# A change to a kernel

A Trainium2 kernel in raw Bass. Each change is traced through the code before it is run; then its result is given, and at the end why.

## The inputs

From the reference program:

~~~python
D_MODEL = 1024
BATCH = 1
SEQ = 512
DEPTH = 2
BLOCK = 128
RET_HEADS = 4
RET_DIM = 128
SB_HEADS = 8
SB_DIM = 64
DIFF_HEADS = 8
DIFF_DIM = 64
REL_BUCKETS = 32
REL_MAX_DIST = 128
D_FF = 2816
CONV_W = 3
ALPHA = (2 * DEPTH) ** 0.25
BETA = (8 * DEPTH) ** -0.25
LN_EPS = 1e-5
ROPE_BASE = 10000.0
RET_W = RET_HEADS * RET_DIM
SB_W = SB_HEADS * SB_DIM
EVEN_IN = 4 * RET_W + 3 * SB_W
EVEN_SPLITS = [RET_W, 2 * RET_W, 3 * RET_W, 4 * RET_W, 4 * RET_W + SB_W, 4 * RET_W + 2 * SB_W]
DIFF_W = DIFF_HEADS * 2 * DIFF_DIM
ODD_IN = 3 * DIFF_W
N_EVEN = (DEPTH + 1) // 2
N_ODD = DEPTH // 2
DEPTH_2 = 1
MEM_LEN = 256
EPS = 1e-6
SSD_INNER = 2 * D_MODEL
SSD_HEAD_DIM = 64
SSD_HEADS = SSD_INNER // SSD_HEAD_DIM
SSD_GROUPS = 4
SSD_HPG = SSD_HEADS // SSD_GROUPS
SSD_STATE = 128
SSD_CONV = 5
SSD_CHUNK = 128
SSD_XBC = SSD_INNER + 2 * SSD_GROUPS * SSD_STATE
ATTN_HEAD_DIM = 64
ATTN_Q_HEADS = D_MODEL // ATTN_HEAD_DIM
ATTN_KV_HEADS = 4
ATTN_WINDOW = 128
ATTN_BLOCK = 128
def setup_inputs(seed=0):
    out = dict(first_inputs(seed))
    for name, value in second_inputs(seed + 1).items():
        if name != "x":
            out[name + "_2"] = value
    return out
def setup_inputs(seed=0):
    import zlib
    import numpy as np
    out = dict(_drawn_inputs(seed))
    spreads = {}
    factors = {'lam_q1': 8.0,
     'lam_q2': 2.918,
     'lam_k2': 4.496,
     'subln_g': 8.0,
     'conv_b': 4.76,
     'norm_mix_g_2': 3.53,
     'conv_b_2': 3.3,
     'ssd_norm_g_2': 5.574,
     'attn_sink_2': 64.0,
     'norm_xattn_g_2': 8.0,
     'norm_mem_g_2': 8.0,
     'norm_ffn_g_2': 4.266,
     'norm_final_g_2': 8.058,
     'd_skip_2': 8.0}
    for name, (base, spread) in spreads.items():
        noise = np.random.default_rng([zlib.crc32(name.encode()), seed]).standard_normal(out[name].shape)
        drawn = base * np.exp(spread * noise) if base else spread * noise
        out[name] = __import__('jax').numpy.asarray(drawn.astype(out[name].dtype))
    for name, factor in factors.items():
        out[name] = (out[name] * factor).astype(out[name].dtype)
    return out
~~~

## The kernel

This version passes the check below. Parts that the changes do not touch are left out, as marked.

~~~python
import math
from contextlib import ExitStack
import numpy as np
import concourse.bass as bass
from concourse import mybir
F32 = mybir.dt.float32
F32R = mybir.dt.float32r
ALU = mybir.AluOpType
ACT = mybir.ActivationFunctionType
AX_X = mybir.AxisListType.X
ds = bass.ds
P = 128
S = 512
CH = S // P
# ... lines 15 to 20 left out
SSD_TILES, GROUPS = 16, 4
# ... lines 22 to 25 left out
RING = 4
BLK = 8
# ... lines 28 to 38 left out
UB, TB = {}, {}
_u = _t = 0
for _name, _tiles, _blocks in STAGES:
    UB[_name], TB[_name] = _u, _t
# ... lines 43 to 63 left out
XH, XL = 0, 8
# ... lines 65 to 74 left out
        first = n.start if isinstance(n, slice) else n
# ... lines 76 to 80 left out
    def at(self, first, offset, lo=0, hi=S):
        if isinstance(offset, int):
            return self[:, first + offset, lo:hi]
        start, _, tensor = next(r for r in self.regions if r[0] <= first < r[0] + r[1])
        return tensor[:, ds(offset + (first - start), 1), lo:hi].rearrange("p a n -> p (a n)")
class Units:
    def __init__(self, base, i=0, per=0):
        self.base, self.i, self.per = base, i, per
    def __add__(self, k):
        return Units(self.base + k, self.i, self.per)
    @property
    def slot(self):
        return self.base % RING
    @property
    def count(self):
        return self.i * self.per + self.base
    @property
    def in_slot(self):
        return self.i * (self.per // RING) + self.base // RING
class Spare:
    def __init__(self, bank, n):
        self.bank, self.in_bank = bank, n
class PsBank:
    def __init__(self, ps, b):
        self.ps, self.b = ps, b
# ... lines 106 to 108 left out
class Tiles:
    def __init__(self, base, i=0, per=0):
        self.base, self.i, self.per = base, i, per
    def __add__(self, k):
        return Tiles(self.base + k, self.i, self.per)
    @property
    def bank(self):
        return self.base % 2
    @property
    def in_bank(self):
        return self.i * (self.per // 2) + self.base // 2
def ffn_stage_numbers(stage):
    return {"up0": 0, "down0": 0, "up1": 1, "down1": 1, "ffn_in": 2, "ffn_out": 2}[stage]
def build(nc, dram, out):
    ctx = ExitStack()
    with ctx:
# ... lines 125 to 128 left out
        A = Slots(place("big", BIG, RES - BIG, F32), place("res_tmp", RES, N_SLOTS - RES, F32))
# ... lines 130 to 136 left out
        acc = [ctx.enter_context(nc.psum_tensor(f"acc{b}", [P, S], F32)) for b in range(2)]
        ps = ctx.enter_context(nc.psum_tensor("ps", [P, 6, S], F32))
# ... lines 139 to 152 left out
        acc_free = [sem(f"acc_free{b}") for b in range(4)]
# ... lines 154 to 200 left out
        def ev(name):
            name = SHARED.get(name, (name, 0))[0]
            if name not in s:
                s[name] = sem(name)
            return s[name]
# ... lines 206 to 210 left out
        def repeat(eng, n, body, peel=0):
            if n - peel > 1:
                with eng.Fori(0, n - peel) as i:
                    body(i)
            else:
                for i in range(n - peel):
                    body(i)
            for i in range(n - peel, n):
                body(i)
        def load_unit(sp, u, wait=True):
# ... lines 221 to 223 left out
            src = dram["stream"][n] if isinstance(n, int) else dram["stream"][ds(n, 1)].rearrange("a p n -> p (a n)")
            sp.dma_start(w_raw[:, u.slot], src).then_inc(landed[u.slot], 16)
        def split_hi(act, u):
            if isinstance(u.count, int) and u.count >= N_UNITS:
                return
            act.wait_ge(landed[u.slot], 16 * (u.in_slot + 1))
            if u.base >= RING:
                act.wait_ge(units_used, (u + (-RING)).count + 1)
            act.activation(w_hi[:, u.slot], w_raw[:, u.slot], ACT.Copy).then_inc(hi_done, 1)
        def split_lo(dve, u):
            if isinstance(u.count, int) and u.count >= N_UNITS:
                return
            dve.wait_ge(hi_done, u.count + 1)
            dve.tensor_tensor(w_lo[:, u.slot], w_raw[:, u.slot], w_hi[:, u.slot].bitcast(F32),
                              ALU.subtract).then_inc(lo_done, 1)
        def product_tile(pe, u, t, hi, lo, blocks=(8,), n=S, ready=None):
# ... lines 240 to 256 left out
        def tile_of(stage, j, i=0):
# ... lines 258 to 307 left out
        def linear_pe(pe, stage, hi, lo, blocks=(8,), n=S, ready=None):
            tiles = dict((a, b) for a, b, _ in STAGES)[stage]
            def body(i, ready=None):
                for j in range(4):
                    product_tile(pe, Units(UB[stage] + j * len(blocks), i, 4 * len(blocks)),
                                 Tiles(TB[stage] + j, i, 4), hi, lo, blocks, n, None if j else ready)
# ... lines 314 to 319 left out
        def tile_done(eng, u, units=1):
            eng.wait_ge(units_used, u.count + units)
        def evacuated(eng, t):
            eng.wait_ge(acc_free[t.bank], t.in_bank + 2)
# ... lines 324 to 355 left out
        def ln_hi_act(act, c, h, b, k):
            act.wait_ge(ev("ln_scaled"), KD * (LN_HALF[c] + h) + k + 1)
            act.activation(AR[:, XH + k, half(h)], A[:, RES + k, half(h)], ACT.Identity,
                           bias=col(b, k)).then_inc(ev("x_hi"), 1)
# ... lines 360 to 491 left out
                def body(i):
                    for j in range(4):
                        u = Units(UB["even_in"] + first + j, i, 4)
                        t = Tiles(TB["even_in"] + first + j, i, 4)
                        tile_done(act, u)
                        act.activation(A.at(BIG, 4 * i + (first + j)), acc[t.bank][:], func,
                                       scale=scale).then_inc(acc_free[t.bank], 1)
                        split_hi(act, u + RING)
# ... lines 500 to 516 left out
            def body(i):
                for j in range(4):
                    split_lo(dve, Units(UB["even_in"] + 8 + j + RING, i, 4))
# ... lines 520 to 534 left out
        LEN = [S - c * P for c in range(CH)]
# ... lines 536 to 577 left out
                def o(h):
                    return A[:, TMP + 6 + h % 2]
# ... lines 580 to 633 left out
        def sb_pe(pe):
# ... lines 635 to 645 left out
            def sums(h):
                pe.wait_ge(ev("sb_sp"), h + 1)
                for c in range(CH):
                    for e in range(c, CH):
                        n = LEN[e]
                        at = OFF[c] + LEN[c] - n
                        mm = pe.matmul(packed(h)[:, at:at + n], tri if e == c else negones,
                                       sb_work(h)[:, OFF[e]:OFF[e] + n], start=False, stop=True,
                                       skip_group_check=True)
                mm.then_inc(ev("sb_arg"), 1)
            def values(h):
# ... lines 657 to 663 left out
                for c in range(CH):
                    mm = pe.matmul(acc[h // 2 % 2][r, c * P:S],
                                   A[:, SV + h // 2, c * P + 64 * (h % 2):c * P + 64 * (h % 2) + 64],
                                   sb_work(h)[:, OFF[c]:OFF[c] + LEN[c]], start=(c == 0), stop=(c == 3),
                                   skip_group_check=True)
# ... lines 669 to 705 left out
        def sb_dve(dve):
            def softplus(h):
# ... lines 708 to 712 left out
                for c in range(CH):
                    d = w[:, OFF[c]:OFF[c] + P]
                    ins = dve.tensor_tensor(d, d, past, ALU.mult)
                ins.then_inc(ev("sb_sp"), 1)
            def mask(h):
                dve.wait_ge(ev("sb_arg"), h + 1)
                for c in range(CH):
                    d = packed(h)[:, OFF[c]:OFF[c] + P]
                    ins = dve.tensor_tensor(d, d, notpast, ALU.add)
# ... lines 722 to 762 left out
        def up_pe(pe, stage):
            c, before = {"up0": (0, "even_out"), "up1": (2, "odd_out")}[stage]
            head_pe(pe, stage, XH, XL, ("x_lo", x_los[stage]), c, before)
        def conv_up_act(act, stage):
            f = ffn_stage_numbers(stage)
            def body(i):
                for q in range(2):
# ... lines 770 to 780 left out
                    act.activation(act_gate, gate, ACT.Silu).then_inc(ev("silu"), 1)
                    act.wait_ge(ev("prod"), n + 1)
                    act.activation(AR.at(GH, 2 * i + q), prod, ACT.Copy).then_inc(ev("g_hi"), 1)
# ... lines 784 to 786 left out
        def conv_up_dve(dve, stage):
            f = ffn_stage_numbers(stage)
            def body(i):
                for q in range(2):
                    up, gate, act_gate, prod = pair_work(q)
                    for m, x in ((0, up), (1, gate)):
# ... lines 793 to 801 left out
                        dve.scalar_tensor_tensor(x[:, 2:S], a[:, 0:S - 2], col(f"cw{f}", tile), x[:, 2:S],
                                                 ALU.mult, ALU.add).then_inc(acc_free[t.bank], 1)
# ... lines 804 to 826 left out
        def down_act(act, stage, c=None, b=None):
# ... lines 828 to 842 left out
            def body(i):
                for j in range(12):
                    split_hi(act, Units(UB[stage] + RING + j, i, 12))
                    if stage == "ffn_out" and j % 3 == 2:
                        n = 4 * i + j // 3
                        evacuated(act, Tiles(TB[stage] + n))
                        square(act, 3, RES, n)
            repeat(act, 2, body, peel=2)
        def down_dve(dve, stage, c=None, g=None, b=None):
# ... lines 852 to 854 left out
            for n in range(KD - TAIL.get(stage, 0)):
# ... lines 856 to 864 left out
                dve.scalar_tensor_tensor(x, x, ALPHA if c is not None else 1.0, acc[t.bank][:],
                                         ALU.mult, ALU.add).then_inc(acc_free[t.bank], 1)
# ... lines 867 to 892 left out
        def bias_act(act):
            act.wait_ge(ev("bias_row"), 1)
            act.activation(two_slots(BIAS_ROW, slice(0, 8)).rearrange("p (b n) -> p b n", b=2), ps[0:8, 0:2, 0:320],
                           ACT.Copy).then_inc(ev("bias_row_sb"), 1)
            act.wait_ge(ev("lam_dot"), 1)
            act.activation(small[:, 10:12], ps[:, 2, 0:2], ACT.Exp).then_inc(ev("lam_exp"), 1)
# ... lines 899 to 911 left out
        def copy_tiles_act(act, stage, first, n, base, scale=1.0):
            def body(i):
                for j in range(4):
                    u = Units(UB[stage] + first + j, i, 4)
                    t = tile_of(stage, first + j, i)
                    tile_done(act, u)
                    act.activation(A.at(base, 4 * i + (first + j)), acc[t.bank][:], ACT.Copy,
                                   scale=scale).then_inc(acc_free[t.bank], 1)
                    split_hi(act, u + RING)
# ... lines 921 to 927 left out
            def body(i):
                for j in range(4):
                    split_lo(dve, Units(UB[stage] + j + RING, i, 4))
# ... lines 931 to 942 left out
        def odd_vt_act(act):
            for n in range(8):
                act.wait_ge(ev("od_vt"), nth("od_vt", n + 1))
                act.activation(A[:, DV + n], ps[:, n % 6], ACT.Copy).then_inc(ev("od_vtok"), 1)
        N_ITEMS = DIFF_H * CH
        ITEM_STAT = 16
        def d_stat(it, k, n=1):
# ... lines 950 to 999 left out
        def diff_act(act):
# ... lines 1001 to 1007 left out
            def turned(it):
# ... lines 1009 to 1012 left out
                act.activation(A[:, TMP + 4 * (h % 2):TMP + 4 * (h % 2) + qt + 1, qt * P:(qt + 1) * P],
                               ps[:, 4 + it % 2, 0:P * (qt + 1)].rearrange("p (c n) -> p c n", n=P),
                               ACT.Copy).then_inc(ev("d_wt"), 1)
# ... lines 1016 to 1020 left out
            def rstd(h):
                q = A[:, DK + h]
                act.wait_ge(ev("d_sum"), h + 1)
                act.activation(q, acc[h % 2][:], ACT.Ln, bias=col("eps"), scale=1.0 / P).then_inc(ev("d_log"), 1)
                act.wait_ge(ev("d_log"), h + 1)
                act.activation(q, q, ACT.Exp, scale=-0.5).then_inc(ev("d_rstd"), 1)
            def y_hi(h):
                act.wait_ge(ev("d_y"), h + 1)
                act.activation(AR[:, DYH + h], A[:, DQ + h], ACT.Copy).then_inc(ev("y_hi"), 1)
# ... lines 1030 to 1091 left out
        def square(act, c, src, k):
            if k >= 2:
                act.wait_ge(ev("sq_sum"), (KD - 1) * c + k - 1)
            act.activation(A[:, TMP + 4 + k % 2], A[:, src + k], ACT.Square).then_inc(ev("rms_sq"), 1)
# ... lines 1096 to 1105 left out
        def rms_rstd_act(act, c):
            act.wait_ge(ev("rms_sum"), nth("rms_sum", c + 1))
            act.activation(ps[:, 2], ps[:, 2], ACT.Ln, bias=col("eps", 1), scale=1.0 / D).then_inc(ev("rms_log"), 1)
            act.wait_ge(ev("rms_log"), nth("rms_log", c + 1))
            act.activation(ps[:, 2], ps[:, 2], ACT.Exp, scale=-0.5).then_inc(ev("rms_rstd"), 1)
        def rms_hi_act(act, c, k):
            act.wait_ge(ev("rms_h"), KD * c + k + 1)
            act.activation(AR[:, XH + k], A[:, TMP + k], ACT.Copy).then_inc(ev("h_hi"), 1)
# ... lines 1114 to 1176 left out
        def mem_rstd_act(act):
# ... lines 1178 to 1180 left out
            act.activation(v, v, ACT.Ln, bias=col("eps", 1), scale=1.0 / D).then_inc(ev("mem_log"), 1)
            act.wait_ge(ev("mem_log"), nth("mem_log", 1))
            act.activation(A[:, MEM_SQ, 0:MEM], v, ACT.Exp, scale=-0.5).then_inc(ev("mem_rstd"), 1)
        def mem_hi_act(act):
            act.wait_ge(ev("resid_x"), 4 * KD)
            for k in range(KD):
                act.wait_ge(ev("mem_n"), nth("mem_n", k + 1))
                act.activation(mem_r(MEM_H, k), mem_a(MEM_N, k), ACT.Copy).then_inc(ev("mem_hi"), 1)
# ... lines 1189 to 1200 left out
        def kv_pe(pe, n):
            u, t = Units(UB["xkv"] + n), Tiles(TB["xkv"] + n)
            pe.wait_ge(acc_free[t.bank], t.in_bank + 1)
# ... lines 1204 to 1212 left out
        def kv_act(act, n):
            u, t = Units(UB["xkv"] + n), Tiles(TB["xkv"] + n)
            tile_done(act, u)
            act.activation(mem_a(MEM_KV, n), acc[t.bank][:, 0:MEM], ACT.Copy).then_inc(acc_free[t.bank], 1)
# ... lines 1217 to 1235 left out
        def norms_act(act, b):
# ... lines 1237 to 1242 left out
            act.activation(ps[:, 1], ps[:, 1], ACT.Ln, bias=col("eps"), scale=1.0 / D).then_inc(ev("ln_log"), 1)
            act.wait_ge(ev("ln_log"), LN_HALF[3] + 1)
            act.activation(ps[:, 1], ps[:, 1], ACT.Exp, scale=-0.5).then_inc(ev("ln_rstd"), 1)
            for k in range(KD):
                act.wait_ge(ev("ln_scaled"), KD * LN_HALF[3] + k + 1)
                act.activation(A[:, RES + k], A[:, RES + k], ACT.Identity, bias=col(b, k)).then_inc(ev("ln_x"), 1)
# ... lines 1249 to 1261 left out
        def norms_dve(dve, g, g2):
# ... lines 1263 to 1280 left out
                rms_scale_dve(dve, 0, g2, k)
                if k % 2 == 0 and k:
                    kv_dve(dve, KV_EARLY + k // 2 - 1)
            for n in range(KV_EARLY + KD // 2 - 1, N_KV):
                kv_dve(dve, n)
            tile_done(dve, Units(UB["xkv"] + N_KV - 1))
            for k in range(KD):
                rms_lo_dve(dve, 0, k)
# ... lines 1289 to 1294 stand in the diff
        LENB = [P * (c + 1) for c in range(CH)]
        FORE = [BACK[c] + LENB[c] for c in range(CH)]
        upto = const[:, CONST["upto"]:CONST["upto"] + P]
# ... lines 1298 to 1305 stand in the diff
            product_tile(pe, Units(UB["bcdt"]), Tiles(TB["bcdt"]), XH, XL, ready=("h_lo", nth("h_lo", 0)))
            def body(i):
                for j in range(4):
                    product_tile(pe, Units(UB["bcdt"] + 1 + j, i, 4), Tiles(TB["bcdt"] + 1 + j, i, 4), XH, XL)
            repeat(pe, 2, body)
            pe.wait_ge(ev("s_rdiag"), 1)
            pe.wait_ge(ev("s_logdt"), 1)
            for k, src in enumerate((R_DIAG, DT)):
                for c in range(CH):
                    mm = pe.transpose(ps[:, 4, 256 * k + 64 * c:256 * k + 64 * c + 64],
                                      A[0:64, src, c * P:(c + 1) * P], ident[0:64, 0:64])
            mm.then_inc(ev("s_tab_t"), 1)
        def conv5_act(act, t, m, x):
            act.activation(x, acc[t.bank][:], ACT.Identity, bias=col("cb2", m),
                           scale=col("cw2", m + 48)).then_inc(ev("c5_now"), 1)
        def conv5_dve(dve, t, count, m, x):
            a = acc[t.bank]
            dve.wait_ge(ev("c5_now"), count + 1)
            for n, j in enumerate((0, 1, 3, 4)):
                d = j - 2
                o, i = (x[:, 0:S - d], a[:, d:S]) if d > 0 else (x[:, -d:S], a[:, 0:S + d])
                ins = dve.scalar_tensor_tensor(o, i, col("cw2", m + 24 * j), o, ALU.mult, ALU.add)
                if n < 3:
                    ins.then_inc(ev("c5_tap"), 1)
                    dve.wait_ge(ev("c5_tap"), 3 * count + n + 1)
                else:
                    ins.then_inc(acc_free[t.bank], 1)
        def bcdt_act(act):
# ... lines 1334 to 1339 left out
            act.activation(d, a, ACT.Abs, bias=par[r, PAR["dtb"]:PAR["dtb"] + 1]).then_inc(ev("s_abs"), 1)
            act.wait_ge(ev("s_abs"), 1)
            act.activation(d, d, ACT.Exp, scale=-1.0).then_inc(ev("s_exp"), 1)
            act.wait_ge(ev("s_exp"), 1)
            act.activation(d, d, ACT.Ln, bias=1.0).then_inc(ev("s_log"), 1)
            act.activation(small[r, 40:41], par[r, PAR["alog"]:PAR["alog"] + 1], ACT.Exp).then_inc(ev("s_a"), 1)
# ... lines 1346 to 1348 left out
            def body(i):
                for j in range(4):
                    u = Units(UB["bcdt"] + 1 + j, i, 4)
                    t = Tiles(TB["bcdt"] + 1 + j, i, 4)
                    tile_done(act, u)
                    conv5_act(act, t, 4 * i + j, A.at(BT, 4 * i + j))
                    split_hi(act, u + RING)
            body(0)
            rows = rows_buf(0)
            act.wait_ge(ev("s_rows"), 8)
            for c in range(CH):
                act.activation(A[0:32, R_DIAG, c * P:(c + 1) * P], rows[0:32, FORE[c]:FORE[c] + P], ACT.Copy)
                at = BACK[c] + c * P
                ins = act.activation(A[32:64, R_DIAG, c * P:(c + 1) * P], rows[32:64, at:at + P], ACT.Copy)
            ins.then_inc(ev("s_rdiag"), 1)
            body(1)
            for n in range(2 * CH):
                evacuated(act, Tiles(TB["bcdt"] + 1 + n))
                act.activation(A[:, BT + n], A[:, BT + n], ACT.Silu).then_inc(ev("s_bc"), 1)
# ... lines 1368 to 1370 left out
            for k in range(2):
                h, g = slice(32 * k, 32 * k + 32), slice(32 - 32 * k, 64 - 32 * k)
                act.activation(tab[:, 1, :, g], tab_t[:, 0, :, h], ACT.Copy).then_inc(ev("s_tab1"), 1)
        def bcdt_dve(dve):
# ... lines 1375 to 1380 left out
            dve.tensor_scalar(e, a, par[r, PAR["dtb"]:PAR["dtb"] + 1], 0.0, ALU.add,
                              ALU.max).then_inc(acc_free[t.bank], 1)
# ... lines 1383 to 1390 left out
            rows = rows_buf(0)
            def running_sums(c):
                dve.tensor_tensor_scan(rows[0:32, FORE[c]:FORE[c] + LEN[c]], A[0:32, ONE_ROWS, 0:LEN[c]],
                                       A[0:32, DA, c * P:S], 0.0, ALU.mult, ALU.add).then_inc(ev("s_rows"), 1)
                n = LENB[c]
                dve.tensor_tensor_scan(rows[32:64, BACK[c]:BACK[c] + n][:, ::-1], A[32:64, ONE_ROWS, 0:n],
                                       A[32:64, DA, 0:n][:, ::-1], 0.0, ALU.mult, ALU.add).then_inc(ev("s_rows"), 1)
            dve.wait_ge(ev("s_ones"), 1)
            def body(i):
                for j in range(4):
                    u = Units(UB["bcdt"] + 1 + j, i, 4)
                    t = Tiles(TB["bcdt"] + 1 + j, i, 4)
                    conv5_dve(dve, t, 4 * i + j, 4 * i + j, A.at(BT, 4 * i + j))
                    split_lo(dve, u + RING)
                    if i == 0:
                        running_sums(j)
# ... lines 1407 to 1410 left out
            for k in range(2):
                h, g = slice(32 * k, 32 * k + 32), slice(32 - 32 * k, 64 - 32 * k)
                dve.tensor_tensor(tab[:, 0, :, h], tab_t[:, 1, :, h], tab[:, 1, :, g],
                                  ALU.subtract).then_inc(ev("s_tab"), 1)
        def ssd_rows_dma(pool):
            rows = rows_buf(0)
            pool.wait_ge(ev("s_rows"), 8)
            for c in range(CH):
                for r, at, n in ((slice(0, 32), FORE[c], LEN[c]), (slice(32, 64), BACK[c], LENB[c])):
# ... lines 1420 to 1438 stand in the diff
                    return ps[64 * b:64 * b + 64, j % 2, lo:hi]
# ... lines 1440 to 1449 stand in the diff
                    pe.wait_ge(ev("s_vsq"), 4 * g + (k + 1))
                    mm = pe.matmul(ps[:, 5], ones, A.at(VH, 4 * g + k), start=(k == 0), stop=(k == 3))
                mm.then_inc(ev("s_vsum"), 1)
            def c_times_b(g, first):
                pe.wait_ge(ev("s_bg"), g + 1)
                if first:
                    pe.wait_ge(ev("s_bc"), 2 * CH)
# ... lines 1457 to 1464 stand in the diff
                    for m in range(2):
                        product_tile(pe, Units(UB["ssd"] + 2 * j + m, g, 8), Tiles(TB["ssd"] + 2 * j + m, g, 8), XH, XL)
                    if j == 0:
                        c_times_b(g, first)
                    if j == 1 and not first:
                        square_sum(g + (-1))
# ... lines 1471 to 1484 stand in the diff
            act.wait_ge(ev("s_bc"), 2 * CH)
            act.wait_ge(ev("kv_out"), nth("kv_out", 16))
            def squares(g):
                for k in range(4):
                    act.wait_ge(ev("s_v"), 4 * g + (k + 1))
                    act.activation(A.at(VH, 4 * g + k), A.at(VL, 4 * g + k), ACT.Square).then_inc(ev("s_vsq"), 1)
            def rstd(g):
                act.wait_ge(ev("s_vsum"), g + 1)
                act.activation(ps[:, 5], ps[:, 5], ACT.Ln, bias=col("eps", 1), scale=1.0 / S).then_inc(ev("s_vlog"), 1)
                act.wait_ge(ev("s_vlog"), g + 1)
                act.activation(ps[:, 5], ps[:, 5], ACT.Exp, scale=-0.5).then_inc(ev("s_vrstd"), 1)
            def highs(g):
                for k in range(4):
                    act.wait_ge(ev("s_bc"), 2 * CH)
                    act.wait_ge(ev("s_vn"), 4 * g + (k + 1))
                    act.activation(AR.at(VH, 4 * g + k), A.at(VL, 4 * g + k), ACT.Copy).then_inc(ev("s_vhi"), 1)
# ... lines 1501 to 1507 stand in the diff
                        ins = act.activation(cb_packed[:, BACK[c]:BACK[c] + c * P], t[:, 0:c * P], ACT.Copy)
                    ins.then_inc(ev("s_cb_rest"), 1)
# ... lines 1510 to 1552 stand in the diff
        def ssd_dve(dve):
            dve.wait_ge(ev("s_tab"), 2)
            dve.memset(small[:, 41:42], 0.0).then_inc(ev("s_pv"), 2 * CH)
            dve.memset(small[:, 42:43], 0.0).then_inc(ev("s_w"), 1)
# ... lines 1557 to 1571 stand in the diff
                dve.wait_ge(ev("s_xt"), f + 1)
                dve.scalar_tensor_tensor(v, A[:, XT + j % 2], col("dskip", f), ps[:, j % 2], ALU.mult,
                                         ALU.add).then_inc(ev("s_v0"), 1)
                dve.wait_ge(ev("s_v0"), f + 1)
                dve.tensor_tensor(v, v, A.at(VH, f), ALU.mult).then_inc(ev("s_v"), 1)
            def scaled(g):
                dve.wait_ge(ev("s_vrstd"), g + 1)
                for k in range(4):
                    v = A.at(VL, 4 * g + k)
                    dve.scalar_tensor_tensor(v, v, col("ssd_g", 4 * g + k), ps[:, 5], ALU.mult,
                                             ALU.mult).then_inc(ev("s_vn"), 1)
            def lows(g):
                for k in range(4):
                    f = 4 * g + k
                    dve.wait_ge(ev("s_vhi"), f + 1)
                    dve.tensor_tensor(AR.at(VL, f), A.at(VL, f), AR.at(VH, f).bitcast(F32),
                                      ALU.subtract).then_inc(ev("s_vlo"), 1)
            def table_diagonals(g):
# ... lines 1590 to 1627 stand in the diff
        MIX = 48
        def br_ssd_pe(pe):
            gated_pe(pe, "br_ssd", VH, VL, (8, 8), ("s_vlo", 0))
        def gated_pe(pe, stage, hi, lo, blocks, ready):
# ... lines 1632 to 1638 stand in the diff
                act.wait_ge(ev("s_pv"), 2 * CH * (SSD_TILES + 1))
            per = 1 + len(blocks)
            def body(i):
                for j in range(4):
                    u, t = Units(UB[stage] + per * j, i, 4 * per), Tiles(TB[stage] + 2 * j, i, 8)
                    tile_done(act, u)
                    if 4 * i + j >= 2:
                        evacuated(act, t + (-3))
                        if first:
                            act.wait_ge(ev("mixed"), 4 * i + j - 1)
                    act.activation(A[:, TMP + j % 2], acc[t.bank][:], ACT.Sigmoid).then_inc(acc_free[t.bank], 1)
                    split_hi(act, u + RING)
                    for m in range(1, per):
                        split_hi(act, u + (m + RING))
            for i in range(2):
                body(i)
        def gated_dve(dve, stage, first, blocks):
            per = 1 + len(blocks)
            def body(i):
                for j in range(4):
                    u, t = Units(UB[stage] + per * j, i, 4 * per), Tiles(TB[stage] + 2 * j, i, 8)
                    n = 8 * first + 4 * i + j
                    m = A.at(MIX, 4 * i + j)
                    for k in range(per - 1):
                        split_lo(dve, u + (k + RING))
# ... lines 1664 to 1666 left out
                    if first:
                        dve.tensor_tensor(g, g, acc[(t + 1).bank][:], ALU.mult).then_inc(acc_free[(t + 1).bank], 1)
                        evacuated(dve, t + 1)
                        dve.tensor_tensor(m, m, g, ALU.add).then_inc(ev("mixed"), 1)
                    else:
                        dve.tensor_tensor(m, g, acc[(t + 1).bank][:], ALU.mult).then_inc(acc_free[(t + 1).bank], 1)
# ... lines 1673 to 1680 left out
        def qkv_act(act):
            stage_evacuated(act, "br_ssd")
            def rotated(n):
# ... lines 1684 to 1688 left out
                for r in range(0, P, 64):
                    act.activation(x[r:r + 32], acc[t.bank][r + 32:r + 64], ACT.Copy)
                    ins = act.activation(x[r + 32:r + 64], acc[t.bank][r:r + 32], ACT.Copy)
                ins.then_inc(ev("q_swap"), 1)
# ... lines 1693 to 1695 left out
            for n in (10, 11):
                u, t = Units(UB["qkv"] + n), Tiles(TB["qkv"] + n)
                tile_done(act, u)
                act.activation(A[:, WQ + n], acc[t.bank][:], ACT.Copy).then_inc(acc_free[t.bank], 1)
                split_hi(act, u + RING)
        def qkv_dve(dve):
            dve.wait_ge(ev("tables_in"), 32)
            for n in range(10):
# ... lines 1704 to 1706 left out
                dve.tensor_tensor(y, acc[t.bank][:], A[:, COS2], ALU.mult).then_inc(acc_free[t.bank], 1)
# ... lines 1708 to 1720 left out
        def transpose_act(act, tiles, chunks, done, copied):
            for n, v in enumerate(tiles):
                act.wait_ge(ev(done), nth(done, n + 1))
                act.activation(A[:, v, 0:chunks * P], ps[:, n % 6, 0:chunks * P], ACT.Copy).then_inc(ev(copied), 1)
# ... lines 1725 to 1727 left out
        def w_stat(it, k, n=1):
# ... lines 1729 to 1783 left out
        def win_act(act):
            transpose_act(act, (WV, WV + 1), CH, "wv_t", "wv_tok")
            table_of_exp_and_ln(act)
            def softmax(it):
# ... lines 1788 to 1794 left out
                act.activation(w_stat(it, 6, 2), w_stat(it, 0, 2), ACT.Exp).then_inc(ev("w_exp"), 1)
            def turned(it):
# ... lines 1797 to 1801 left out
                for b in range(2):
                    t = w_turned(f, b) + first
                    act.activation(A[:, t:t + n, qt * P:(qt + 1) * P],
                                   ps[:, 4 + b, 0:n * P].rearrange("p (c n) -> p c n", n=P),
                                   ACT.Copy).then_inc(ev("w_wt"), 1)
            def result(f):
                act.wait_ge(ev("w_o"), nth("w_o", f + 1))
                act.activation(AR[:, WOH + f], acc[f % 2][:], ACT.Copy).then_inc(ev("wo_hi"), 1)
# ... lines 1810 to 1864 left out
        def mix_act(act):
            for k in range(KD):
                act.wait_ge(ev("mixed"), k + 1)
                act.activation(AR[:, MH + k], A[:, MIX + k], ACT.Copy).then_inc(ev("m_hi"), 1)
# ... lines 1869 to 1881 left out
        def residual_dve(dve, stage, c):
            for n in range(KD):
# ... lines 1884 to 1886 left out
                dve.tensor_tensor(x, x, acc[t.bank][:], ALU.add).then_inc(acc_free[t.bank], 1)
# ... lines 1888 to 1938 left out
        def xattn_act(act):
# ... lines 1940 to 1947 left out
            def turned(it):
# ... lines 1949 to 1953 left out
                act.activation(A[:, t:t + MC, qt * P:(qt + 1) * P],
                               ps[:, 4 + it % 2, 0:MEM].rearrange("p (c n) -> p c n", n=P),
                               ACT.Copy).then_inc(ev("x_wt"), 1)
            def result(h, k):
                n = XD * h + k
                act.wait_ge(ev("x_o"), nth("x_o", n + 1))
                act.activation(AR[:, XOH + n], acc[k][:], ACT.Copy).then_inc(ev("xo_hi"), 1)
# ... lines 1961 to 2004 left out
        def ffn_act(act):
            def body(i):
                for q in range(2):
                    gate, _, _, prod = pair_work(q)
                    u, t = Units(UB["ffn_in"] + 2 * q, i, 4), Tiles(TB["ffn_in"] + 2 * q, i, 4)
                    tile_done(act, u)
                    act.activation(gate, acc[t.bank][:], ACT.Silu).then_inc(acc_free[t.bank], 1)
                    split_hi(act, u + RING)
                    split_hi(act, u + (1 + RING))
                    act.wait_ge(ev("prod"), 44 + 2 * i + q + 1)
                    act.activation(AR.at(GH, 2 * i + q), prod, ACT.Copy).then_inc(ev("g_hi"), 1)
            repeat(act, 11, body)
        def ffn_dve(dve):
            def body(i):
                for q in range(2):
# ... lines 2020 to 2025 left out
                    dve.tensor_tensor(prod, gate, acc[(t + 1).bank][:], ALU.mult).then_inc(acc_free[(t + 1).bank], 1)
# ... lines 2027 to 2100 left out
        def _(pool):
# ... lines 2102 to 2123 left out
            pool.wait_ge(ev("s_vlo"), SSD_TILES)
# ... lines 2125 to 2143 left out
        def _(dve):
            for b in range(4):
                dve.memset(small[:, 2 + b:3 + b], 0.0).then_inc(acc_free[b], 1)
# ... lines 2147 to 2151 left out
def unit_stack(w, blocks):
    k, n = w.shape
    t = w.reshape(k // P, P, n // P, P).transpose(2, 1, 0, 3)
    parts, at = [], 0
    for m in blocks:
        part = np.zeros((n // P, P, BLK, P), w.dtype)
        part[:, :, :m] = t[:, :, at:at + m]
        parts.append(part)
        at += m
    return np.stack(parts, 1).reshape(-1, P, BLK * P)
def columns(v):
    return np.asarray(v).reshape(-1, P).T
def interleave(a, b, axis):
    n = a.shape[axis] // P
    a, b = (np.moveaxis(x, axis, 0).reshape(n, P, *np.moveaxis(x, axis, 0).shape[1:]) for x in (a, b))
    return np.moveaxis(np.stack([a, b], 1).reshape(2 * n * P, *a.shape[2:]), 0, axis)
def pairs(w, axis=-1):
    a, b = np.split(w, 2, axis)
    return interleave(a, b, axis % w.ndim)
def stream_arrays(x):
    parts = [
        unit_stack(x["w_in_even"][0], (8,)), unit_stack(x["w_out_even"][0], (8,)),
        unit_stack(pairs(x["w_up"][0]), (8,)), unit_stack(x["w_down"][0], DOWN),
        unit_stack(x["w_in_odd"][0], (8,)), unit_stack(x["w_out_odd"][0], (8,)),
        unit_stack(pairs(x["w_up"][1]), (8,)), unit_stack(x["w_down"][1], DOWN),
        unit_stack(x["w_xattn_kv_2"][0], (8,)),
    ]
    w = x["w_in_2"][0]
    at = np.cumsum([0, 2048, 2048, 1024, 64, 1024, 256, 256, 1024, 1024]).tolist()
    z, xs, bc, dt, q, k, v, g_ssd, g_attn = (w[:, a:b] for a, b in zip(at[:-1], at[1:]))
    heads = np.concatenate([np.arange(64 * h, 64 * h + 64) for h in HEAD_ORDER])
    def with_gates(gate, branch, blocks):
        gate, branch = unit_stack(gate, (8,)), unit_stack(branch, blocks)
# ... lines 2185 to 2191 stand in the diff
        unit_stack(x["w_mix_out_2"][0], (8,)), unit_stack(x["w_xattn_q_2"][0], (8,)),
        unit_stack(x["w_xattn_out_2"][0], (8,)),
        unit_stack(pairs(x["w_ffn_in_2"][0]), (8,)), unit_stack(x["w_ffn_out_2"][0], DOWN),
    ]
    return parts
def par_array(x):
    par = np.zeros((P, N_PAR), np.float32)
    def put(name, a):
        par[:a.shape[0], PAR[name]:PAR[name] + a.shape[1]] = a
    for l in range(2):
# ... lines 2202 to 2204 left out
        put(f"cb{l}", columns(pairs(x["conv_b"][l])))
# ... lines 2206 to 2267 left out
def kernel(**inputs):
# ... lines 2269 to 2280 left out
    dram = {n: nc.dram_tensor(f"in_{n}", a.shape, mybir.dt.from_np(a.dtype), kind="ExternalInput").ap()
            for n, a in arrays.items()}
    for n, shape in (("scratch_bias", [DIFF_H, P, 640]), ("scratch_rows", [32, 2560]), ("scratch_x", [P, KD, S]),
                     ("scratch_kv", [P, KD, S])):
        dram[n] = nc.dram_tensor(n, shape, F32, kind="Internal").ap()
# ... lines 2286 to 2289 left out
~~~

## The check

Each version is built for the chip and then run in the instruction-level simulator with its race detector on. The run must end, and the outputs must be finite and agree with the reference within bounds. A version can fail by a data race, a semaphore race, a deadlock, NaN or inf, wrong values, a read of memory that it has not written, or a refusal by the build. The simulator fills memory that was never written with NaN and refuses most reads of bytes that still belong to an earlier tile. The race detector takes semaphore waits and drains, with what follows from them, as order. Queue order serves between TensorE's matmuls and transposes, except in the row-tile case below; on another engine it does not order a compute instruction's write after an earlier compute instruction's read, whatever the distance. It also counts as data races, when nothing orders them, two engines on one PSUM bank and 32-partition quadrant, reads included; two matmuls from different row tiles of one tiling mode into one bank and quadrant; and two Pool instructions in which different Q7 cores both read or both write the same 16 partitions, the cores being counted from each operand's start partition. A wait on an engine's compute instruction covers its earlier compute instructions. Most reads of SBUF or PSUM bytes last written under another tensor's name are refused, padding included.

## Change 1, to the kernel above

~~~diff
--- before.py
+++ after.py
@@ -1289,6 +1289,7 @@
         BT, CT, CB, TAB, ROWS, BG = 48, 52, 60, 65, 66, 31
         DT, DA, ONE_ROWS, R_DIAG = 56, 57, 58, 59
         XT, XTOK, VH, VL = 56, 58, 16, 32
+        ODD_EARLY, ODD_LATE = (VH + 12, 16), (BT, 4)
         SCR_ROWS, SCR_X, SCR_KV = dram["scratch_rows"], dram["scratch_x"], dram["scratch_kv"]
         N_PAIRS = CH * (S + P)
         BACK = [(S + P) * c for c in range(CH)]
@@ -1298,8 +1299,18 @@
         onward = const[:, CONST["onward"]:CONST["onward"] + P]
         def rows_buf(b):
             return A[:, ROWS + 5 * b:ROWS + 5 * b + 5].rearrange("p b n -> p (b n)")
-        def part(b, c):
-            return rows_buf(b)[:, BACK[c]:BACK[c] + S + P]
+        def both(f, c):
+            if f % 2 == 0 or c >= 2:
+                return A[:, ROWS:ROWS + 10].rearrange("p (b m) n -> p b (m n)", b=2), BACK[c]
+            first, apart = ODD_EARLY if f < 11 else ODD_LATE
+            return A[:, first:first + 2 * apart].rearrange("p (b m) n -> p b (m n)", b=2), BACK[c]
+        def part(f, b, c):
+            rows, at = both(f, c)
+            return rows[:, b, at:at + S + P]
+        def back(f, b, c):
+            return part(f, b, c)[:, 0:LENB[c]]
+        def fore(f, b, c):
+            return part(f, b, c)[:, LENB[c]:S + P]
         cb_packed = A[:, CB:CB + 5].rearrange("p b n -> p (b n)")
         tab = A[:, TAB].rearrange("p (k c h) -> p k c h", k=2, c=CH)
         def bcdt_pe(pe):
@@ -1420,19 +1431,21 @@
                     pool.dma_start(SCR_ROWS[:, at:at + n], rows[r, at:at + n]).then_inc(ev("s_rows_out"), 16)
             pool.wait_ge(ev("s_rows_out"), 2 * CH * 16)
             pool.wait_ge(ev("s_rdiag"), 1)
-            def body(i):
+            for f in range(SSD_TILES):
                 for c in range(CH):
+                    before = f - 1 if c < 2 else f
                     for b in range(2):
-                        pool.wait_ge(ev("s_pv"), 8 * i + (2 * c + b + 1))
-                        src = SCR_ROWS[ds(2 * i + b, 1), BACK[c]:BACK[c] + S + P].to_broadcast([P, S + P])
-                        pool.dma_start(part(b, c), src).then_inc(ev(f"s_row_in{b}{c}"), 16)
-            repeat(pool, SSD_TILES, body)
-        CB_BANK = (3, 4, 5, 2)
+                        if before >= 0:
+                            pool.wait_ge(ev("s_pv"), 8 * before + 2 * c + b + 1)
+                        src = SCR_ROWS[2 * f + b:2 * f + b + 1, BACK[c]:BACK[c] + S + P].to_broadcast([P, S + P])
+                        pool.dma_start(part(f, b, c), src).then_inc(ev(f"s_row_in{b}{c}"), 16)
+        def cb_bank(g, c):
+            return (3, 4, 5, 0 if g else 1)[c]
         def ssd_pe(pe):
             def heads(f, j, first=False):
                 pe.wait_ge(ev("s_xtok"), f + 1)
                 if not first or j >= 2:
-                    pe.wait_ge(ev("s_v0"), f + (-1))
+                    pe.wait_ge(ev("s_v0"), f - 1)
                 def x(b, c):
                     return A[:, XTOK + j % 2, c * P + 64 * b:c * P + 64 * b + 64]
                 def o(b, lo, hi):
@@ -1440,10 +1453,10 @@
                 for c in range(CH):
                     pe.wait_ge(ev("s_w"), 8 * f + (2 * c + 3))
                     for b in range(2):
-                        pe.matmul(o(b, c * P, S), x(b, c), rows_buf(b)[:, FORE[c]:FORE[c] + LEN[c]], start=(c == 0),
-                                  stop=False, skip_group_check=True)
+                        pe.matmul(o(b, c * P, S), x(b, c), fore(f, b, c), start=(c == 0), stop=False,
+                                  skip_group_check=True)
                     for b in range(2):
-                        pe.matmul(o(b, 0, LENB[c]), x(b, c), rows_buf(b)[:, BACK[c]:BACK[c] + LENB[c]],
+                        pe.matmul(o(b, 0, LENB[c]), x(b, c), back(f, b, c),
                                   start=False, stop=(c == 3), skip_group_check=True).then_inc(ev("s_pv"), 1)
             def square_sum(g):
                 for k in range(4):
@@ -1457,8 +1470,8 @@
                     pe.wait_ge(ev("s_tab"), 2)
                 for c in range(CH):
                     if c == 3 and not first:
-                        pe.wait_ge(ev("s_xtok"), 4 * g)
-                    pe.matmul(ps[:, CB_BANK[c]], A[:, BG, c * P:(c + 1) * P], A.at(CT, g), start=True,
+                        pe.wait_ge(ev("s_v0"), 4 * g - 1)
+                    pe.matmul(ps[:, cb_bank(g, c)], A[:, BG, c * P:(c + 1) * P], A.at(CT, g), start=True,
                               stop=True).then_inc(ev("s_cbt"), 1)
             def group(g, first=False):
                 for j in range(4):
@@ -1471,14 +1484,12 @@
                     if j or not first:
                         heads(4 * g + (j - 1), (j - 1) % 4, first)
                     pe.wait_ge(ev("s_xt"), 4 * g + j + 1)
-                    if j == 0:
-                        pe.wait_ge(ev("s_cb_rest"), 4 * g + 4)
                     for c in range(CH):
                         mm = pe.transpose(ps[:, 2, c * P:(c + 1) * P], A[:, XT + j % 2, c * P:(c + 1) * P], ident)
                     mm.then_inc(ev("s_xtt"), 1)
-            group(0, True)
-            with pe.Fori(1, GROUPS) as g:
-                group(g)
+            for g in range(GROUPS):
+                group(g, g == 0)
+            product_tile(pe, Units(UB["br_ssd"]), Tiles(TB["br_ssd"]), XH, XL)
             heads(SSD_TILES - 1, 3)
             square_sum(GROUPS - 1)
         def ssd_act(act):
@@ -1501,7 +1512,7 @@
             def table_rest(g):
                 for c in range(CH):
                     act.wait_ge(ev("s_cb"), 4 * g + c + 1)
-                    t = ps[:, CB_BANK[c]]
+                    t = ps[:, cb_bank(g, c)]
                     if c < 3:
                         ins = act.activation(cb_packed[:, FORE[c] + P:FORE[c] + LEN[c]], t[:, (c + 1) * P:S], ACT.Copy)
                     if c > 0:
@@ -1510,43 +1521,42 @@
             def group(g, first=False):
                 for j in range(4):
                     f = 4 * g + j
-                    uz, tz = Units(UB["ssd"] + 2 * j, g, 8), Tiles(TB["ssd"] + 2 * j, g, 8)
+                    ux, tx = Units(UB["ssd"] + 8 * g + 2 * j), Tiles(TB["ssd"] + 8 * g + 2 * j)
                     if j == 1 and not first:
-                        squares(g + (-1))
-                    if j == 2:
-                        act.activation(A[:, BG], A.at(BT, g + 1), ACT.Copy).then_inc(ev("s_bg"), 1)
-                    tile_done(act, uz + 1)
+                        squares(g - 1)
+                    if j == 2 and g < GROUPS - 1:
+                        act.activation(A[:, BG], A[:, BT + g + 1], ACT.Copy).then_inc(ev("s_bg"), 1)
+                    tile_done(act, ux)
                     x = A[:, XT + j % 2]
                     if not first or j >= 2:
-                        act.wait_ge(ev("s_v0"), f + (-1))
-                    conv5_act(act, tz + 1, 8 + f, x)
-                    act.activation(A.at(VH, f), acc[tz.bank][:], ACT.Silu).then_inc(acc_free[tz.bank], 1)
-                    split_hi(act, uz + RING)
-                    split_hi(act, uz + 1 + RING)
+                        act.wait_ge(ev("s_v0"), f - 1)
+                    conv5_act(act, tx, 8 + f, x)
+                    split_hi(act, ux + RING)
+                    evacuated(act, tx)
+                    act.activation(x, x, ACT.Silu).then_inc(ev("s_xt"), 1)
+                    tile_done(act, ux + 1)
+                    act.activation(A[:, VH + f], acc[(tx + 1).bank][:], ACT.Silu).then_inc(acc_free[(tx + 1).bank], 1)
                     if j == 0:
                         table_rest(g)
-                    evacuated(act, tz + 1)
-                    act.activation(x, x, ACT.Silu).then_inc(ev("s_xt"), 1)
                     if j == 3 and not first:
-                        highs(g + (-1))
-                    act.wait_ge(ev("s_xtt"), f + 1)
-                    act.activation(A[:, XTOK + j % 2], ps[:, 2], ACT.Copy).then_inc(ev("s_xtok"), 1)
+                        highs(g - 1)
                     table_of_exp_and_ln(act)
                     if j == 1 and not first:
-                        rstd(g + (-1))
+                        rstd(g - 1)
                     for c in range(CH):
+                        if c == 2:
+                            act.wait_ge(ev("s_xtt"), f + 1)
+                            act.activation(A[:, XTOK + j % 2], ps[:, 2], ACT.Copy).then_inc(ev("s_xtok"), 1)
+                            split_hi(act, ux + 1 + RING)
                         act.wait_ge(ev("s_cap"), 4 * f + (c + 1))
                         for b in range(2):
-                            w = rows_buf(b)
-                            for k, at, n in ((0, FORE[c], LEN[c]), (1, BACK[c], LENB[c])):
+                            for k, w in ((0, fore(f, b, c)), (1, back(f, b, c))):
                                 head = g * 8 + (2 * j + b + 32 * k)
-                                x = w[:, at:at + n]
-                                ins = act.activation(x, x, ACT.Exp, bias=tab[:, 0, c, ds(head, 1)])
+                                ins = act.activation(w, w, ACT.Exp, bias=tab[:, 0, c, head:head + 1])
                             ins.then_inc(ev("s_e"), 1)
             act.activation(A[:, BG], A[:, BT], ACT.Copy).then_inc(ev("s_bg"), 1)
-            group(0, True)
-            with act.Fori(1, GROUPS) as g:
-                group(g)
+            for g in range(GROUPS):
+                group(g, g == 0)
             squares(GROUPS - 1)
             rstd(GROUPS - 1)
             highs(GROUPS - 1)
@@ -1557,15 +1567,16 @@
             def cap(f, head, c):
                 for b in range(2):
                     dve.wait_ge(ev(f"s_row_in{b}{c}"), 16 * (f + 1))
-                x = A[:, ROWS:ROWS + 10].rearrange("p (b m) n -> p b (m n)", b=2)
-                x = x[:, :, (S + 2 * P) * c:(S + 2 * P) * c + 2 * P].rearrange("p b (k n) -> p b k n", k=2)
+                rows, at = both(f, c)
+                x = rows[:, :, at + c * P:at + c * P + 2 * P].rearrange("p b (k n) -> p b k n", k=2)
                 own = tab[:, 1, c].rearrange("p (k h) -> p h k", k=2)
                 own = own[:, ds(head, 2)].rearrange("p h (k o) -> p h k o", o=1).to_broadcast([P, 2, 2, P])
                 dve.tensor_tensor(x, x, own, ALU.min).then_inc(ev("s_cap"), 1)
-            def times_cb(f, b, c):
-                dve.wait_ge(ev("s_e"), 8 * f + (2 * c + b + 1))
-                w, cb = part(b, c), cb_packed[:, BACK[c]:BACK[c] + S + P]
-                dve.tensor_tensor(w, w, cb, ALU.mult).then_inc(ev("s_w"), 1)
+            def times_cb(f, c):
+                for b in range(2):
+                    dve.wait_ge(ev("s_e"), 8 * f + (2 * c + b + 1))
+                    w, cb = part(f, b, c), cb_packed[:, BACK[c]:BACK[c] + S + P]
+                    dve.tensor_tensor(w, w, cb, ALU.mult).then_inc(ev("s_w"), 1)
             def out(f, j):
                 v = A.at(VL, f)
                 dve.wait_ge(ev("s_pv"), 8 * f + 4 * CH)
@@ -1590,38 +1601,37 @@
                 dve.wait_ge(ev("s_w"), 32 * g + 1)
                 for c in range(CH):
                     dve.wait_ge(ev("s_cbt"), 4 * g + c + 1)
-                    t = ps[:, CB_BANK[c], c * P:(c + 1) * P]
+                    t = ps[:, cb_bank(g, c), c * P:(c + 1) * P]
                     at = BACK[c] + c * P
                     dve.tensor_tensor(cb_packed[:, FORE[c]:FORE[c] + P], t, upto, ALU.mult)
                     dve.tensor_tensor(cb_packed[:, at:at + P], t, onward, ALU.mult).then_inc(ev("s_cb"), 1)
             def group(g, first=False):
                 for j in range(4):
                     f = 4 * g + j
-                    uz, tz = Units(UB["ssd"] + 2 * j, g, 8), Tiles(TB["ssd"] + 2 * j, g, 8)
-                    x = A[:, XT + j % 2]
-                    conv5_dve(dve, tz + 1, f + 8, f + 8, x)
+                    ux, tx = Units(UB["ssd"] + 8 * g + 2 * j), Tiles(TB["ssd"] + 8 * g + 2 * j)
+                    conv5_dve(dve, tx, f + 8, f + 8, A[:, XT + j % 2])
+                    cap(f, g * 8 + 2 * j, 0)
+                    cap(f, g * 8 + 2 * j, 1)
+                    split_lo(dve, ux + RING)
                     if j == 0:
                         table_diagonals(g)
-                    split_lo(dve, uz + RING)
-                    split_lo(dve, uz + 1 + RING)
-                    if j == 2 and not first:
-                        scaled(g + (-1))
-                    if j or not first:
-                        out(4 * g + (j - 1), (j - 1) % 4)
-                    if j == 0:
                         dve.wait_ge(ev("s_cb"), 4 * g + 4)
                         dve.wait_ge(ev("s_cb_rest"), 4 * g + 4)
+                    times_cb(f, 0)
+                    if j or not first:
+                        out(f - 1, (j - 1) % 4)
+                    times_cb(f, 1)
+                    if j == 2 and not first:
+                        scaled(g - 1)
+                    cap(f, g * 8 + 2 * j, 2)
+                    cap(f, g * 8 + 2 * j, 3)
+                    split_lo(dve, ux + 1 + RING)
                     if j == 3 and not first:
-                        lows(g + (-1))
-                    for c in range(CH + 1):
-                        if c < CH:
-                            cap(f, g * 8 + 2 * j, c)
-                        if c:
-                            times_cb(f, 0, c - 1)
-                            times_cb(f, 1, c - 1)
-            group(0, True)
-            with dve.Fori(1, GROUPS) as g:
-                group(g)
+                        lows(g - 1)
+                    times_cb(f, 2)
+                    times_cb(f, 3)
+            for g in range(GROUPS):
+                group(g, g == 0)
             out(SSD_TILES - 1, 3)
             scaled(GROUPS - 1)
             lows(GROUPS - 1)
@@ -1632,7 +1642,8 @@
             per = 1 + len(blocks)
             for j in range(KD):
                 u, t = Units(UB[stage] + per * j), Tiles(TB[stage] + 2 * j)
-                product_tile(pe, u, t, XH, XL)
+                if j or stage != "br_ssd":
+                    product_tile(pe, u, t, XH, XL)
                 product_tile(pe, u + 1, t + 1, hi, lo, blocks, ready=None if j else ready)
         def gated_act(act, stage, first, blocks):
             if not first:
@@ -2185,7 +2196,7 @@
         return np.concatenate([gate[:, None], branch.reshape(8, len(blocks), P, BLK * P)], 1).reshape(-1, P, BLK * P)
     parts += [
         unit_stack(np.concatenate([dt, np.zeros_like(dt), bc], 1), (8,)),
-        unit_stack(interleave(z, xs, 1), (8,)),
+        unit_stack(interleave(xs, z, 1), (8,)),
         with_gates(g_ssd, x["w_branch_ssd_2"][0], (8, 8)),
         unit_stack(np.concatenate([q[:, heads], k, v], 1), (8,)),
         with_gates(g_attn, x["w_branch_attn_2"][0][heads], (8,)),
~~~

### Trace

1. The diff, hunk by hunk.
 - Constants: `ODD_EARLY = (28, 16)` and `ODD_LATE = (48, 4)` are new.
 - Helpers: `both`, `part(f, b, c)`, `back` and `fore` replace `part(b, c)`. Odd tiles with c < 2 leave ROWS.
 - `ssd_rows_dma`: a Python loop over 16 tiles, new `s_pv` thresholds, the same semaphores `s_row_in{b}{c}`. `cb_bank` replaces `CB_BANK`, so c = 3 moves from bank 2 to bank 1 or 0.
 - `ssd_pe`: new operands, `s_v0` wait in `c_times_b`, `s_cb_rest` wait removed, loop unrolled, first `br_ssd` product moved before `heads(15)`.
 - `ssd_act`: x tile before z tile, XTOK copy and second `split_hi` moved between exps c = 1 and c = 2.
 - `ssd_dve`: caps, products, `out`, `scaled` and `lows` reordered.
 - `gated_pe`: skips the moved product. Weights: `interleave(xs, z, 1)`.

2. Addresses. BACK[c] = 640c. For c = 0, 1 an odd early tile covers elements 0..1279 from slot 28 (b = 0) and from slot 44 (b = 1), so slots 28..30 and 44..46. Late tiles cover 48..50 and 52..54. `back` is LENB[c] = 128(c+1) long and `fore` is 640 − LENB[c] = LEN[c], starting at FORE[c]. The cap start `at + c * P` is 768c, the old value. These agree.

3. Do the odd buffers hit live data? Tile 9 is the last early one. `VH + 12` is first written at f = 12, after Activation waited `s_xtt` for tile 11, which follows `heads(9)` on TensorE. `out(12)` is later still. Tile 11 overwrites 48..50 and 52..54: the last BT copy from these is BT + 2 at f = 6, and CT + 2 (slot 54) is read at f = 8. Its load waits `s_pv` ≥ 81, a matmul of `heads(9)`. BT + 3 and CT + 3 are slots 51 and 55, outside. BG is slot 31, outside. Inside the stage the choice closes. Whether slots 28..30 and 44..46 were still a source of the `kv_out` DMAs at f = 1 depends on left-out definitions; nothing rests on that here.

4. Buffer reuse by the loads. `ssd_dve` raises `s_pv` by 8 at once, so `8 * before + 2 * c + b + 1` means that matmul (c, b) of `heads(before - 1)` is done. For c < 2, before = f − 1, hence `heads(f-2)`, the previous user of that parity's buffer. For c ≥ 2 it is `heads(f-1)`. At f = 0 with c < 2 no wait is made, but `s_rows_out` ≥ 128 and `s_rdiag` cover the readers of `rows_buf(0)`. The data addresses are protected against early overwriting.

5. Are the semaphores protected the same way? Loads end in
 `pool.dma_start(part(f, b, c), src).then_inc(ev(f"s_row_in{b}{c}"), 16)`
 and Vector reads after
 `dve.wait_ge(ev(f"s_row_in{b}{c}"), 16 * (f + 1))`.
 The name has b and c but no parity. By hand for b = c = 0:
 - f = 0: before = −1, no wait, DMA into ROWS issued, +16 on `s_row_in00`.
 - f = 0, c = 2 and 3: the waits are `s_pv` ≥ 5..8, all met by the Vector memset's +8.
 - f = 1: before = 0, wait `s_pv` ≥ 1, met by the same memset. DMA into slot 28 issued, +16 on `s_row_in00`.
 Nothing between the two issues waits for the first DMA. The memset follows `s_tab`, not `s_row_in00`. Both can be in flight on one semaphore, while `cap(0, 0, 0)` waits for 16.

6. Could another chain complete the first load first? The only printed consumer of `s_row_in00` is `cap`, and the loads for f = 1 need no `cap(0, ...)`: `s_pv` from real matmuls is first needed at f = 1, c = 2 (≥ 13, `heads(0)` c = 2). So the chain is absent at f = 0/1. Middle trip f = 6: the load into ROWS needs `heads(4)` c = 0, and the load for f = 7 needs `s_pv` ≥ 49, `heads(5)` c = 0, with the Pool queue also past `s_pv` ≥ 56, all of `heads(5)`. `heads(5)` needs `times_cb(5, 3)`, which Vector issues before `cap(6, ..., 0)`. So load 6 need not have landed before load 7 is issued. Last pair: load 15 follows `heads(13)`, and nothing there shows load 14 landed. The fault repeats at all tiles for c = 0, 1 and both b.

7. Does issue order from the one Pool queue save it? The Trainium skill's DMA page says that DMAs on the same engine and queue are not ordered in completion, that each transfer's increment of 16 comes from several SDMA engines, and that two in-flight DMAs sharing a semaphore let a later one's completions fill the count. It asks for one semaphore per in-flight slot. The earlier kernel met that: its load f for every c waited for `heads(f-1)`, whose operands came through `cap(f-1, c)` and thus through the wait on load f − 1. The prefetch removes exactly this edge for c < 2. For c = 2, 3 it remains: load f follows `heads(f-1)`.

8. PSUM banks. At g = 0, c = 3 uses bank 1, and `heads(1)` writes it only after `s_w` ≥ 11, behind Vector's `s_cb_rest` wait. At g ≥ 1 it uses bank 0 after `s_v0` ≥ 4g − 1, the read of `out(4g-2)` with j = 2, bank 0. `heads(4g)` follows `s_cb_rest` through `s_w`. Bank 2 now holds only transposes, and `s_xtok` waited in `heads(f-1)` frees it. This closes.

9. Deadlock. At step f, Activation waits `s_xtt` ≥ f + 1 before exp c = 2. TensorE gets there after `heads(f-1)`, which needs `s_w` of f − 1 only. Vector's `out(f-1)` needs the same `heads`. `cap(f, 2)` needs row loads after `heads(f-1)` c = 2. `split_lo(ux + 1 + RING)` needs the Activation split, which precedes its `s_cap` wait for c = 2. No cycle.

10. Tiles and weights. x now has the even tile and unit, z the odd one, matching `interleave(xs, z, 1)`. `hi_done` and `lo_done` are raised in unit order on both engines. Unit 0 of `br_ssd` is unit 32 of the stage, split at f = 14 as `ux + RING`. Its accumulator is freed by the conv of x 15. `gated_pe` skips it once. This closes.

11. Weighing. Addresses, banks, arithmetic and progress close. The remaining fault is `s_row_in{0,1}{0,1}`: a wait for 16(f + 1) that increments of load f + 1 can meet in place of load f's. It appears at the first `cap` and is first of all a semaphore race; a data race on the row buffer is its consequence. Wrong values are less likely, since the earlier load usually lands first. The forecast is a semaphore race, with some doubt over how strictly same-queue DMA increments are judged.

Verdict before the run: it fails with a semaphore race (chance of passing: 22 in 100).

### Result

The version failed with a semaphore race.

~~~text
SemaphoreRace: DVE (I-20009) waits for semaphore $130 s_row_in00 >= 16, which can be met by Pool (I-164) (incremented it to 16) and also by Pool (I-177) (incremented it to 32): on hardware the wait may pass after either.
~~~

## Trying a fix

Step 5 found this: DVE's wait for `s_row_in00` >= 16 is `cap(0, 0, 0)`; I-164 and I-177 are the loads of tiles 0 and 1. Each parity needs its own semaphore. Giving `s_row_in{b}{c}` at c < 2 to parity, with both b counted, covers all four.

~~~diff
--- before.py
+++ after.py
@@ -1439,5 +1439,6 @@
                             pool.wait_ge(ev("s_pv"), 8 * before + 2 * c + b + 1)
                         src = SCR_ROWS[2 * f + b:2 * f + b + 1, BACK[c]:BACK[c] + S + P].to_broadcast([P, S + P])
-                        pool.dma_start(part(f, b, c), src).then_inc(ev(f"s_row_in{b}{c}"), 16)
+                        landing = f % 2 if c < 2 else b
+                        pool.dma_start(part(f, b, c), src).then_inc(ev(f"s_row_in{landing}{c}"), 16)
         def cb_bank(g, c):
             return (3, 4, 5, 0 if g else 1)[c]
@@ -1566,6 +1567,9 @@
             dve.memset(small[:, 42:43], 0.0).then_inc(ev("s_w"), 1)
             def cap(f, head, c):
-                for b in range(2):
-                    dve.wait_ge(ev(f"s_row_in{b}{c}"), 16 * (f + 1))
+                if c < 2:
+                    dve.wait_ge(ev(f"s_row_in{f % 2}{c}"), 32 * (f // 2 + 1))
+                else:
+                    for b in range(2):
+                        dve.wait_ge(ev(f"s_row_in{b}{c}"), 16 * (f + 1))
                 rows, at = both(f, c)
                 x = rows[:, :, at + c * P:at + c * P + 2 * P].rearrange("p b (k n) -> p b k n", k=2)
~~~

For c < 2 the wait for 32(f // 2 + 1) counts both loads of tile f. The next increments on that semaphore come from tile f + 2, after `heads(f)` and so after this wait. No semaphore is added, and each final count stays 256. The main risk is a hidden data race: the load of tile 1 writes slots 28..30 and 44..46, and Pool may not have waited for `kv_out` in left-out lines. Chance of passing: 77 in 100.

The patched version passed the check.

The run confirms that the four `s_row_in` waits for c < 2 no longer race and that nothing hidden fails the check; the patched version was not run on a chip. It is a cure: the parity buffers and the prefetch stay. Nothing is given up, since `cap` already waited for both b loads. The `kv_out` risk in the forecast rested on left-out lines, and the check reports no race there.

## Why change 1 failed

The rule is in the message and on the Trainium skill's DMA page: DMAs in flight together on one semaphore can fill each other's count when a wait takes only part of it, and the page asks for one semaphore per in-flight slot. Before the change, load f of every c followed the wait on load f − 1 in `cap(f-1, c)`, through `heads(f-1)`. A chip could be harmed too, with `cap` taking rows not fully landed; not run.

The trace in hindsight. The forecast was right, by the real cause. Steps 5 to 7 decided it.

Two details are false. Step 6: "The fault repeats at all tiles" should be tiles 0 to 14, since no load 16 exists to meet the wait of tile 15. Step 9: `heads(f-1)` "needs `s_w` of f − 1 only" omits its waits on `s_xtok` ≥ f and, after the first two tiles, `s_v0` ≥ f − 2; both come from earlier work, so there is still no cycle.

Step 3 left open whether `kv_out` still read slots 28..30 and 44..46. The patched version keeps those addresses and passed, so the check finds no fault there. The doubt in step 11 about same-queue DMA increments is settled: the checker reports them where, as here, a wait can be met by either load's.

To carry over. When a change prefetches a DMA into a second buffer, check that its completion semaphore is split as well, or that every increment which a wait does not count is ordered after that wait or after the increments which it counts. Loads that one wait counts together may share a semaphore, as the two b loads of a tile do in the patch.
